# A change to a kernel

A Trainium2 kernel in Tile. Each change is traced through the code before it is run; then its result is given, and at the end why.

## The inputs

From the reference program:

~~~python
D_MODEL = 1024
BATCH = 1
SEQ = 512
DEPTH = 2
N_MIXERS = 2
N_CONV = (DEPTH + 1) // 2
N_ATTN = DEPTH // 2
CONV_WIDTH = 31
N_HEADS = 8
HEAD_DIM = D_MODEL // (2 * N_HEADS)
V_DIM = 2 * HEAD_DIM
Q_BLOCK = 128
NUM_BUCKETS = 32
MAX_EXACT = NUM_BUCKETS // 2
MAX_DISTANCE = 128
D_FF = int(math.ceil(8 * D_MODEL / 3 / 256) * 256)
PLE_DIM = 256
EPS = 1e-6
kernel_name = "hybrid_conformer_diffattn_trunk"
_drawn_inputs = setup_inputs
def setup_inputs(seed: int = 0) -> dict:
    key = jax.random.key(seed)
    ks = iter(jax.random.split(key, 64))
    f32 = jnp.float32
    def nrm(shape, scale):
        return jax.random.normal(next(ks), shape, f32) * scale
    def gain(shape):
        return 1.0 + nrm(shape, 0.05)
    D = D_MODEL
    return {
        "x": nrm((BATCH, SEQ, D), 1.0),
        "p": nrm((DEPTH, BATCH, SEQ, PLE_DIM), 1.0),
        "conv_norm_g": gain((N_CONV, D)),
        "conv_w_pw1": nrm((N_CONV, D, 2 * D), D ** -0.5),
        "conv_b_pw1": nrm((N_CONV, 2 * D), 0.02),
        "conv_dw_w": nrm((N_CONV, CONV_WIDTH, D), CONV_WIDTH ** -0.5),
        "conv_dw_b": nrm((N_CONV, D), 0.02),
        "conv_ln_g": gain((N_CONV, D)),
        "conv_ln_b": nrm((N_CONV, D), 0.02),
        "conv_w_pw2": nrm((N_CONV, D, D), D ** -0.5),
        "conv_b_pw2": nrm((N_CONV, D), 0.02),
        "attn_norm_g": gain((N_ATTN, D)),
        "attn_w_qkv": nrm((N_ATTN, D, 3 * D), D ** -0.5),
        "attn_q_norm_g": gain((N_ATTN, HEAD_DIM)),
        "attn_k_norm_g": gain((N_ATTN, HEAD_DIM)),
        "attn_lambda_q1": nrm((N_ATTN, HEAD_DIM), 0.1),
        "attn_lambda_k1": nrm((N_ATTN, HEAD_DIM), 0.1),
        "attn_lambda_q2": nrm((N_ATTN, HEAD_DIM), 0.1),
        "attn_lambda_k2": nrm((N_ATTN, HEAD_DIM), 0.1),
        "attn_sub_norm_g": gain((N_ATTN, V_DIM)),
        "attn_w_o": nrm((N_ATTN, D, D), D ** -0.5),
        "rel_bias": nrm((NUM_BUCKETS, N_HEADS), 0.5),
        "ffn_norm_g": gain((DEPTH, D)),
        "ffn_w_gate": nrm((DEPTH, D, D_FF), D ** -0.5),
        "ffn_w_up": nrm((DEPTH, D, D_FF), D ** -0.5),
        "ffn_w_down": nrm((DEPTH, D_FF, D), D_FF ** -0.5),
        "ple_norm_g": gain((DEPTH, D)),
        "ple_w_gate": nrm((DEPTH, D, D), D ** -0.5),
        "ple_w_proj": nrm((DEPTH, PLE_DIM, D), PLE_DIM ** -0.5),
    }
def setup_inputs(seed=0):
    import zlib
    import numpy as np
    out = dict(_drawn_inputs(seed))
    spreads = {}
    factors = {'conv_b_pw1': 3.077,
     'conv_ln_b': 3.371,
     'attn_q_norm_g': 3.123,
     'attn_k_norm_g': 3.233,
     'attn_lambda_k1': 2.939,
     'attn_lambda_k2': 4.573,
     'attn_sub_norm_g': 2.749,
     'ple_norm_g': 5.69}
    for name, (base, spread) in spreads.items():
        noise = np.random.default_rng([zlib.crc32(name.encode()), seed]).standard_normal(out[name].shape)
        drawn = base * np.exp(spread * noise) if base else spread * noise
        out[name] = __import__('jax').numpy.asarray(drawn.astype(out[name].dtype))
    for name, factor in factors.items():
        out[name] = (out[name] * factor).astype(out[name].dtype)
    return out
~~~

## The kernel

This version passes the check below. Lines that stand in the diff are not repeated here, as marked.

~~~python
import math
from functools import partial
from contextlib import ExitStack
import numpy as np
import concourse.bass as bass
import concourse.tile as tile
from concourse import mybir
from concourse._compat import with_exitstack
from concourse.masks import make_identity
F32 = mybir.dt.float32
F32R = mybir.dt.float32r
AF = mybir.ActivationFunctionType
ALU = mybir.AluOpType
AX = mybir.AxisListType
PSUM = bass.MemoryType.PSUM
DRAM = bass.MemoryType.DRAM
P = 128
S = 512
D = 1024
NC = D // P
NH = 8
DH = 64
KW = 31
DFF = 2816
FC = DFF // P
PARTS = [(0, 8), (8, 8), (16, 6)]
EPS = 1e-6
LAMBDA_INIT = 0.8 - 0.6 * math.exp(-0.3 * 1)
NEG = -1.0e30
RW = 640
VEC = {}
_at = 0
# ... lines 33 to 50 stand in the diff
    psum = ctx.enter_context(tc.tile_pool(name="ps", bufs=1, space=PSUM))
    dram = ctx.enter_context(tc.tile_pool(name="dr", bufs=1, space=DRAM))
    uid = [0]
    def sb(shape, tag, bufs, dt=F32):
        uid[0] += 1
        return pool.tile(shape, dt, tag=tag, name=f"{tag}_{uid[0]}", bufs=bufs)
    def ps(tag, bufs, shape=(P, S)):
        uid[0] += 1
        return psum.tile(list(shape), F32, tag=tag, name=f"{tag}_{uid[0]}", bufs=bufs)
    mm = lambda: ps("mm", 4)
    sc = lambda: ps("sc", 2)
    tp = lambda: ps("tp", 2)
    wk = lambda dt=F32, shape=(P, S): sb(list(shape), "wk", 4, dt)
# ... lines 64 to 82 stand in the diff
        hi = sb([P, 1024], "whi", 4, F32R)
        lo = sb([P, 1024], "wlo", 4, F32R)
        for k in range(pieces):
            cut = slice(k * n // pieces, (k + 1) * n // pieces)
            nc.sync.dma_start(raw[:, cut], wts[i, :, cut])
# ... lines 88 to 94 stand in the diff
        T.matmul(acc, al, bh, start=first, stop=False)
        T.matmul(acc, ah, bl, start=False, stop=False)
        return T.matmul(acc, ah, bh, start=False, stop=last)
# ... lines 98 to 104 stand in the diff
        V.scalar_tensor_tensor(lo, src, scale, f(hi), ALU.mult, ALU.subtract)
    class Norm:
        def __init__(self, g, acc_engine=None):
            self.g, self.u, self.acc = g, [], sb([P, S], "acc", 1)
            self.eng = acc_engine or G
        def chunk(self, c):
            hi = sb([P, S], f"A{2 * c}", 1, F32R)
            lo = sb([P, S], f"A{2 * c + 1}", 1, F32R)
            split_scaled(h[c], col(self.g, c), hi, lo)
            self.u.append((hi, lo))
            if c == 0:
                A.activation(self.acc, h[c], AF.Square)
            else:
                sq = wk()
                A.activation(sq, h[c], AF.Square)
                self.eng.tensor_tensor(self.acc, self.acc, sq, ALU.add)
        def columns(self):
            t = tp()
# ... lines 123 to 131 stand in the diff
    def rsqrt_cols(src, n, inv):
        v = sb([P, 8], "v8", 2)
        last_v[0] = V.tensor_scalar(v[:, :n], src, inv, EPS, ALU.mult, ALU.add)
# ... lines 135 to 141 stand in the diff
            ident.unsqueeze(1).to_broadcast([P, 4, P]),
# ... lines 143 to 148 stand in the diff
    norm = Norm("conv_g")
    def load(c):
        return lambda: nc.sync.dma_start(h[c], xT[c])
    w0 = weight(pieces=2, between=(load(0),))
    norm.chunk(0)
    w1 = weight(pieces=2, between=(load(1), load(2)))
# ... lines 155 to 183 stand in the diff
            step()
        A.copy(o, acc)
        return o
    y = []
# ... lines 188 to 195 stand in the diff
        acc = mm()
        for k in range(NC):
# ... lines 198 to 223 stand in the diff
        a, b = PE_TAPS[c], PE_TAPS[c] + POOL_TAPS[c]
        pacc = wk()
        for j in range(a, b):
            if j == a:
                A.activation(pacc, tap(j), AF.Identity, scale=wt(c, j), bias=col("dw_b", c))
            else:
# ... lines 230 to 245 stand in the diff
    def moments(c):
        if c == 0:
            t = sums["first"] = tp()
            T.matmul(t, ones, y[0], start=True, stop=True)
            A.activation(shift[0], t[0:1, :], AF.Copy, scale=-1.0 / P)
            V.scalar_tensor_tensor(shift[1], t[0:1, :], -1.0 / P, f(shift[0]), ALU.mult, ALU.subtract)
        if c < SHIFT:
            V.scalar_tensor_tensor(y[c], sums["first"], -1.0 / P, y[c], ALU.mult, ALU.add)
        if c < SHIFT - 1:
            return
        for i in range(SHIFT) if c == SHIFT - 1 else (c,):
            if i == 0:
                sums["sq"] = tp()
            if i == 1:
                sums["mean"] = tp()
            sq = wk()
            A.activation(sq, y[i], AF.Square)
            if i > 0:
                T.matmul(sums["mean"], ones, y[i], start=(i == 1), stop=(i == NC - 1))
            last_moment[0] = T.matmul(sums["sq"], ones, sq, start=(i == 0), stop=(i == NC - 1))
# ... lines 266 to 272 stand in the diff
        if c > 0:
            pg = half(wg)
            pe_taps(c - 1)
            pa = half(wa)
        tg, ta = big(), big()
        V.tensor_tensor(tg, pg, rb, ALU.mult)
        A.activation(tg, tg, AF.Sigmoid, bias=col("b_pw1", 8 + c))
        V.tensor_tensor(ta, pa, rb, ALU.mult)
# ... lines 281 to 290 stand in the diff
            moments(0)
        elif c > 3:
# ... lines 293 to 302 stand in the diff
    for at, t in ((4, sums["mean"]), (0, sums["sq"])):
        for b in range(4):
            V.tensor_tensor_reduce(
                out=junk[:, b * P : (b + 1) * P], in0=t[:, b * P : (b + 1) * P], in1=ident,
                scale=1.0 / D, scalar=0.0, op0=ALU.mult, op1=ALU.add, accum_out=vs[:, at + b : at + b + 1],
# ... lines 308 to 314 stand in the diff
        for c in range(NC):
            if c < 3:
                V.tensor_tensor(y[c], y[c], drow, ALU.add)
# ... lines 318 to 329 stand in the diff
            if c < NC:
                V.tensor_tensor(y[c], y[c], lrow, ALU.mult)
                A.activation(y[c], y[c], AF.Silu, scale=col("ln_g", c), bias=col("ln_b", c))
                z.append((sb([P, S], f"A{2 * c}", 1, F32R), sb([P, S], f"A{2 * c + 1}", 1, F32R)))
# ... lines 334 to 344 stand in the diff
                    before(k)
                for w_, a_ in zip(ws, accs):
                    mm3(a_, wpart(w_, k), src[k], k == 0, k == n_in - 1)
                    if after:
                        after()
            for i in range(g):
                consume(m + i, accs[i])
            m += g
    norm = Norm("ffn_g0")
# ... lines 354 to 360 stand in the diff
            hid = []
            for i in range(n):
                wg, wu = weight(), weight()
# ... lines 364 to 369 stand in the diff
                    rb = norm.rows()
                tg, tu = big(), big()
                V.tensor_tensor(tg, pg, rb, ALU.mult)
                A.activation(tg, tg, AF.Silu)
                V.tensor_tensor(tu, pu, rb, ALU.mult)
                V.tensor_tensor(tu, tu, tg, ALU.mult)
                hl = sb([P, 2, S], f"B{i}", 1, F32R)
                A.copy(hl[:, 0], tu)
                V.tensor_tensor(hl[:, 1], tu, f(hl[:, 0]), ALU.subtract)
                hid.append((hl[:, 0], hl[:, 1]))
            def add(m, acc):
                V.tensor_tensor(h[m], acc, h[m], ALU.add)
# ... lines 382 to 403 stand in the diff
    oh = sb([33, RW], "C0", 2)
    nc.scalar.dma_start(oh, onehot)
    brow = sb([NH, RW], "C1", 2)
    for k in range(2):
        t = tp()
        T.matmul(t[0:NH, 0 : RW // 2], rl, oh[:, k * (RW // 2) : (k + 1) * (RW // 2)], start=True, stop=True)
        V.tensor_copy(brow[:, k * (RW // 2) : (k + 1) * (RW // 2)], t[0:NH, 0 : RW // 2])
    scr = dram.tile([NH, RW], F32, tag="scr", name="scr")
    nc.scalar.dma_start(scr, brow)
    def bias(hd):
        b = sb([P, S], "bias", 2)
        nc.scalar.dma_start(b, bass.AP(scr.tensor, scr.offset + hd * RW, [[1, P], [1, S]]))
        return b
    lv = wk(F32, (P, 4, DH))
    nc.scalar.dma_start(lv, bass.AP(lamv.tensor, lamv.offset, [[0, P], [DH, 4], [1, DH]]))
    V.tensor_tensor(lv[:, 0:2], lv[:, 0:2], lv[:, 2:4], ALU.mult)
    lam = sb([P, 4], "lam", 1)
    V.tensor_reduce(out=lam[:, 0:2], in_=lv[:, 0:2], op=ALU.add, axis=AX.X)
    A.activation(lam[:, 0:2], lam[:, 0:2], AF.Exp)
    V.tensor_tensor(lam[:, 2:3], lam[:, 1:2], lam[:, 0:1], ALU.subtract)
    V.tensor_scalar(lam[:, 3:4], lam[:, 2:3], -LAMBDA_INIT, None, ALU.add)
    mlam = lam[:, 3:4]
    gains = sb([P, 2], "gains", 1)
    V.tensor_scalar(gains[:, 0:1], col("q_g"), float(DH) ** -0.5, None, ALU.mult)
# ... lines 428 to 435 stand in the diff
            for j in range(2)
        ]
    def tokens(ws, tb, between=()):
        acc = mm()
        for k in range(NC):
            a = tuple(t[:, tb * P : (tb + 1) * P] for t in u[k])
            mm3(acc, a, ws[k], k == 0, k == NC - 1)
            if k < len(between) and between[k]:
                between[k]()
        if rcol[0] is None:
            r = sb([P, 4], "rcol", 1)
            V.tensor_copy(r, norm.columns())
# ... lines 448 to 472 stand in the diff
        q3 = q.rearrange("p (g d) -> p g d", g=8)
# ... lines 474 to 489 stand in the diff
            biases[hd] = bias(hd)
# ... lines 491 to 520 stand in the diff
        n = (qb + 1) * P
        t = tp()
        for k in range(qb + 1):
            T.transpose(t[:, k * P : (k + 1) * P], w_[:, k * P : (k + 1) * P], ident)
        hi, lo = sb([P, S], "wth", 2, F32R), sb([P, S], "wtl", 2, F32R)
        A.copy(hi[:, :n], t[:, :n])
        V.tensor_tensor(lo[:, :n], t[:, :n], f(hi[:, :n]), ALU.subtract)
        state[hd, qb] = hi, lo
    oacc = {}
    osb = {}
    def stage_a(hd, qb):
        if qb % 2 == 0:
            oacc[hd, qb // 2] = mm()
        o = oacc[hd, qb // 2][:, (qb % 2) * 2 * P : (qb % 2 + 1) * 2 * P]
        hi, lo = state[hd, qb]
        for k in range(qb + 1):
            cut = slice(k * P, (k + 1) * P)
            T.matmul(o, hi[:, cut], val[hd, k], start=(k == 0), stop=False)
# ... lines 539 to 545 stand in the diff
            V.tensor_tensor(half, t4[:, :, 0], half, ALU.add)
        if qb == 3:
            o_ = osb[hd]
            sq = wk()
# ... lines 550 to 556 stand in the diff
    def stage_o(hd):
        t = tp()
        for i in range(4):
            T.transpose(t[:, i * P : (i + 1) * P], osb[hd][:, i * P : (i + 1) * P], ident)
        hi = sb([P, S], f"A{2 * hd}", 1, F32R)
        lo = sb([P, S], f"A{2 * hd + 1}", 1, F32R)
        split_scaled(t, gains[:, 1:2], hi, lo)
# ... lines 564 to 584 stand in the diff
        if stages:
            n, s = stages.pop(0)
# ... lines 587 to 605 stand in the diff
        pp.append(project(ph, m, w, o, step))
    def heads_until(k):
        while done[0] <= k:
            step()
    norm = Norm("ffn_g1")
    def add_attn(m, acc):
        V.tensor_tensor(h[m], acc, h[m], ALU.add)
        norm.chunk(m)
# ... lines 614 to 622 stand in the diff
def _moving(w):
    return w.reshape(4, 2, P, S).transpose(0, 2, 1, 3).reshape(4, P, 2 * S)
def _onehot():
    i = np.arange(RW)
    n = i - (P - 1)
    m = np.maximum(n, 1).astype(np.float32)
    large = 16 + (np.log(m / np.float32(16)) / np.float32(math.log(8)) * np.float32(16)).astype(np.int32)
    b = np.where(n < 16, np.maximum(n, 0), np.minimum(large, 31))
    oh = np.zeros((33, RW), np.float32)
    keep = n >= 0
    oh[b[keep], i[keep]] = 1.0
    oh[32, ~keep] = NEG
    return oh
def _layout(a):
    def pad(t):
        return np.concatenate([t, np.zeros(t.shape[:2] + (1024 - t.shape[2],), t.dtype)], 2) if t.shape[2] < 1024 else t
    tiles = []
    pw1 = _stationary(a["conv_w_pw1"][0])
    for c in range(NC):
        tiles += [pw1[8 + c], pw1[c]]
    def proj(i):
        t = _stationary(a["ple_w_proj"][i])
        return [t[4 * j : 4 * j + 4].transpose(1, 0, 2).reshape(P, 1024) for j in range(2)]
    def ffn(i):
        g, u = _stationary(a["ffn_w_gate"][i]), _stationary(a["ffn_w_up"][i])
        r = []
        for f0, n in PARTS:
            for c in range(f0, f0 + n):
                r += [g[c], u[c]]
            r += list(pad(_stationary(a["ffn_w_down"][i][f0 * P : (f0 + n) * P])))
        return r
    tiles += proj(0)
    tiles += list(_stationary(a["conv_w_pw2"][0]))
# ... lines 656 to 672 stand in the diff
        "conv_g": a["conv_norm_g"][0], "b_pw1": a["conv_b_pw1"][0], "dw_b": a["conv_dw_b"][0],
        "ln_g": a["conv_ln_g"][0], "ln_b": a["conv_ln_b"][0], "b_pw2": a["conv_b_pw2"][0],
        "attn_g": a["attn_norm_g"][0], "ffn_g0": a["ffn_norm_g"][0], "ffn_g1": a["ffn_norm_g"][1],
# ... lines 676 to 687 stand in the diff
        "lamv": np.stack([a[f"attn_lambda_{n}"][0] for n in ("q1", "q2", "k1", "k2")]),
    }
def kernel(**inputs):
    import concourse.bacc as bacc
    from concourse.bass_utils import run_bass_kernel_spmd
    arrays = {k: np.ascontiguousarray(v) for k, v in _layout({k: np.asarray(v) for k, v in inputs.items()}).items()}
    nc = bacc.Bacc("TRN2", target_bir_lowering=False, num_devices=1)
    ins = {
        k: nc.dram_tensor(f"in_{k}", v.shape, mybir.dt.from_np(v.dtype), kind="ExternalInput").ap()
        for k, v in arrays.items()
    }
    out = nc.dram_tensor("out_t", (NC, P, S), F32, kind="ExternalOutput").ap()
    with tile.TileContext(nc, schedule_with_timeline_sim=True) as tc:
        trunk(tc, *ins.values(), out)
    r = run_bass_kernel_spmd(nc, [{f"in_{k}": v for k, v in arrays.items()}], core_ids=[0])
    got = np.asarray(r.results[0]["out_t"])
    return np.ascontiguousarray(got.reshape(D, S).T)[None]
~~~

## The check

Each version is built for the chip and then run in the instruction-level simulator with its race detector on. The run must end, and the outputs must be finite and agree with the reference within bounds. A version can fail by a data race, a semaphore race, a deadlock, NaN or inf, wrong values, a read of memory that it has not written, or a refusal by the build. The simulator fills memory that was never written with NaN and refuses most reads of bytes that still belong to an earlier tile. Tile gives a tile its slot at its first write; tiles of one tag take their slots in the order in which the code first writes them, while other ready work may be reordered; a deadlock over slots is found when the kernel is built.

## Change 1, to the kernel above

~~~diff
--- before.py
+++ after.py
@@ -33,18 +33,30 @@
 for _n, _c in (
     ("conv_g", 8), ("b_pw1", 16), ("dw_b", 8), ("ln_g", 8), ("ln_b", 8), ("b_pw2", 8),
     ("attn_g", 8), ("ffn_g0", 8), ("ffn_g1", 8), ("ple_g0", 8), ("ple_g1", 8),
-    ("sub_g", 1), ("q_g", 1), ("k_g", 1), ("dw_w", 8 * KW),
+    ("sub_g", 1), ("q_g", 1), ("k_g", 1),
 ):
     VEC[_n] = (_at, _c)
     _at += _c
 NV = _at
-N_PW1, N_PROJ, N_PW2, N_PLE, N_V, N_QK, N_WO = 16, 2, 8, 8, 8, 16, 8
-N_FFN = sum(2 * n + NC for _, n in PARTS)
 SHIFT = 2
-PE_TAPS = (0, 5, 5, 6, 6, 7, 10, 18)
-POOL_TAPS = (12, 11, 11, 11, 11, 11, 10, 5)
+WARM = 9
+ZW = 3
+ALONE = (7,)
+CUTS = 2
+PE_TAPS = (0, 7, 3, 8, 3, 4, 1, 14)
+POOL_TAPS = (8, 10, 12, 8, 14, 14, 11, 7)
+TAPS = [(c, j) for c in range(NC) for j in range(0, PE_TAPS[c], 4)]
+KDUP = "A"
+HALVES = slice(0, DH), slice(DH, P)
+LT = 2
+LA = 3
+SQ_ACT = True
+PACK = True
+E1 = True
+GLO = 1
+QKV = (("q", 0, (0, 0, 0, 0)), ("v", 0, (0, 0, 0, 0)), ("q", 1, (2, 2, 2, 2)), ("q", 2, (0, 1, 1, 2)), ("v", 1, (1, 1, 1, 1)), ("q", 3, (2, 2, 2, 2)))
 @with_exitstack
-def trunk(ctx, tc, xT, pT, wts, vec, rel, onehot, lamv, out):
+def trunk(ctx, tc, xT, pT, wts, diag, dww, vec, rel, onehot, lamv, out):
     nc = tc.nc
     V, A, G, T = nc.vector, nc.scalar, nc.gpsimd, nc.tensor
     pool = ctx.enter_context(tc.tile_pool(name="sb", bufs=1))
@@ -64,19 +76,24 @@
     big = lambda dt=F32, shape=(P, S): sb(list(shape), "big", 5, dt)
     f = lambda ap: ap.bitcast(F32)
     vt = sb([P, NV], "vec", 1)
-    NVA = VEC["dw_w"][0]
-    nc.scalar.dma_start(vt[:, :NVA], vec[:, :NVA])
+    nc.scalar.dma_start(vt, vec)
     def col(name, i=0):
         a, _ = VEC[name]
         return vt[:, a + i : a + i + 1]
     ident = sb([P, P], "ident", 1)
     make_identity(nc, ident)
-    ones = sb([P, P], "ones", 1)
-    V.memset(ones, 1.0)
+    ones_r = sb([P, P], "ones", 1, F32R)
+    ones = f(ones_r)
+    t = wk()[:, 0:P]
+    V.memset(t, 1.0)
+    V.tensor_copy(ones_r, t)
     mhalf = sb([P, 8], "mhalf", 1)
     V.memset(mhalf, -0.5)
+    t = tp()
+    for k in range(WARM):
+        T.matmul(t[:, 0:P], ident, ones, start=True, stop=True)
     wnext = [0]
-    def weight(n=1024, pieces=1, between=()):
+    def weight(n=1024, pieces=1, between=(), eng=V):
         i = wnext[0]
         wnext[0] += 1
         raw = sb([P, 1024], "wraw", 2)
@@ -88,7 +105,7 @@
             if k < len(between):
                 between[k]()
             A.copy(hi[:, cut], raw[:, cut])
-            V.tensor_tensor(lo[:, cut], raw[:, cut], f(hi[:, cut]), ALU.subtract)
+            eng.tensor_tensor(lo[:, cut], raw[:, cut], f(hi[:, cut]), ALU.subtract)
         return hi, lo
     def mm3(acc, a, b, first, last):
         (ah, al), (bh, bl) = a, b
@@ -98,7 +115,7 @@
     def wpart(w, k):
         return tuple(t[:, k * P : (k + 1) * P] for t in w)
     def both(t):
-        return t[0], t[1]
+        return t[:, 0], t[:, 1]
     h = [sb([P, S], f"h{c}", 1) for c in range(NC)]
     def split_scaled(src, scale, hi, lo):
         A.activation(hi, src, AF.Copy, scale=scale)
@@ -123,9 +140,11 @@
             for b in range(4):
                 T.matmul(t[:, b : b + 1], self.acc[:, b * P : (b + 1) * P], ones[:, 0:1], start=True, stop=True)
             return rsqrt_cols(t[:, 0:4], 4, 1.0 / D)
+        def diagonal(self):
+            self.dg = diagonal(self.columns())
         def rows(self):
             r = sb([P, S], "rb", 1)
-            A.copy(r, to_rows(self.columns()))
+            A.copy(r, spread(self.dg))
             return r
     last_v = [None]
     last_pow = [None]
@@ -135,7 +154,7 @@
         r = sb([P, 8], "r8", 2)
         last_pow[0] = G.tensor_tensor(r[:, :n], v[:, :n], mhalf[:, :n], ALU.pow)
         return r[:, :n]
-    def to_rows(r):
+    def diagonal(r):
         dg = wk()
         V.tensor_tensor(
             dg.rearrange("p (b t) -> p b t", b=4),
@@ -143,6 +162,8 @@
             r.unsqueeze(2).to_broadcast([P, 4, P]),
             ALU.mult,
         )
+        return dg
+    def spread(dg):
         t = tp()
         T.matmul(t, ones, dg, start=True, stop=True)
         return t
@@ -155,29 +176,25 @@
     pairs = [(w1, w0)]
     for c in range(3, NC):
         load(c)()
-    nc.sync.dma_start(vt[:, NVA:], vec[:, NVA:])
+    dwt = sb([P, NC * KW], "C4", 2)
+    nc.sync.dma_start(dwt, dww)
     for c in range(1, NC):
         norm.chunk(c)
-    NPE = max(PE_TAPS)
-    dwh = sb([P, NC, NPE], "dwh", 1, F32R)
-    dwl = sb([P, NC, NPE], "dwl", 1, F32R)
-    dww = vt[:, VEC["dw_w"][0] : VEC["dw_w"][0] + NC * KW].rearrange("p (c j) -> p c j", c=NC)[:, :, 0:NPE]
-    A.copy(dwh, dww)
-    V.tensor_tensor(dwl, dww, f(dwh), ALU.subtract)
-    def pfeatures(layer):
-        raw = sb([P, 1024], "wraw", 2)
-        nc.sync.dma_start(raw, pT[layer])
-        hi, lo = sb([P, 1024], "C1", 2, F32R), sb([P, 1024], "C2", 2, F32R)
-        A.copy(hi, raw)
-        V.tensor_tensor(lo, raw, f(hi), ALU.subtract)
-        return hi, lo
+    def pfeatures(layer, parts):
+        for k, (hi, lo) in enumerate(parts):
+            raw = sb([P, 1024], "wraw", 2)[:, :S]
+            nc.sync.dma_start(raw, pT[layer, :, k * S : (k + 1) * S])
+            A.copy(hi, raw)
+            (G if layer == 0 else V).tensor_tensor(lo, raw, f(hi), ALU.subtract)
+        return parts
+    ph = pfeatures(0, [(sb([P, S], t, 2, F32R), sb([P, S], t, 2, F32R)) for t in ("wth", "wtl")])
     def project(ph, m, w, o, step=lambda: None):
         acc = mm()
         for k in range(2):
             mm3(
                 acc,
                 wpart(w, 2 * (m % 4) + k),
-                tuple(t[:, k * S : (k + 1) * S] for t in ph),
+                ph[k],
                 k == 0,
                 k == 1,
             )
@@ -188,8 +205,6 @@
     PAD = KW - 1
     ups = {}
     accs = {}
-    dgs = [0]
-    parts = {}
     last_tap = [None]
     rb = None
     def half(w):
@@ -198,26 +213,23 @@
             mm3(acc, wpart(w, k), norm.u[k], k == 0, k == NC - 1)
         return acc
     def wt(c, j):
-        return col("dw_w", c * KW + j)
+        return dwt[:, c * KW + j : c * KW + j + 1]
     def pe_taps(c):
         acc = accs[c] = sc() if c < NC - 2 else mm()
         if not PE_TAPS[c]:
             return
-        uh, ul = parts[c]
         for j in range(PE_TAPS[c]):
-            if j % 2 == 0:
-                dg = sb([P, 4, P], f"D{dgs[0] % 8}", 1, F32R)
-                dgs[0] += 1
-            dh, dl = dg[:, j % 2 * 2], dg[:, j % 2 * 2 + 1]
-            A.activation(dh, ident, AF.Copy, scale=f(dwh[:, c, j : j + 1]))
-            A.activation(dl, ident, AF.Copy, scale=f(dwl[:, c, j : j + 1]))
-            last_tap[0] = mm3(
-                acc, (dh, dl), (uh[:, j : j + S], ul[:, j : j + S]),
-                j == 0, j == PE_TAPS[c] - 1 and c < SHIFT,
+            if j % 4 == 0:
+                n = min(4, PE_TAPS[c] - j)
+                dg = sb([P, 4, P], f"D{TAPS.index((c, j)) % 6}", 1)
+                nc.sync.dma_start(dg[:, :n], diag[TAPS.index((c, j)), :, :n])
+            last_tap[0] = T.matmul(
+                acc, dg[:, j % 4], ups[c][:, j : j + S],
+                start=(j == 0), stop=(j == PE_TAPS[c] - 1 and c < SHIFT),
             )
         if c >= SHIFT:
-            T.matmul(acc, one1, shift[0], start=False, stop=False)
-            last_tap[0] = T.matmul(acc, one1, shift[1], start=False, stop=True)
+            T.matmul(acc, ones_r[0:1, :], shift[0], start=False, stop=False)
+            last_tap[0] = T.matmul(acc, ones_r[0:1, :], shift[1], start=False, stop=True)
     def other_taps(c):
         up, acc = ups[c], accs[c]
         tap = lambda j: up[:, j : j + S]
@@ -230,16 +242,18 @@
                 pr = sb([P, S], f"C{2 + j % 2}", 2)
                 A.activation(pr, tap(j), AF.Copy, scale=wt(c, j))
                 G.tensor_tensor(pacc, pacc, pr, ALU.add)
-        if not a:
-            V.tensor_scalar(acc, tap(b), wt(c, b), None, ALU.mult)
+        yc = sb([P, S], f"B{c}", 1)
+        alone = c in ALONE
+        sum_ = yc if alone else acc
+        if alone or not a:
+            V.tensor_scalar(sum_, tap(b), wt(c, b), None, ALU.mult)
             b += 1
         for j in range(b, KW):
-            V.scalar_tensor_tensor(acc, tap(j), wt(c, j), acc, ALU.mult, ALU.add)
-        yc = sb([P, S], f"B{c}", 1)
-        V.tensor_tensor(yc, acc, pacc, ALU.add)
+            V.scalar_tensor_tensor(sum_, tap(j), wt(c, j), sum_, ALU.mult, ALU.add)
+        if alone and a:
+            V.tensor_tensor(yc, yc, acc, ALU.add)
+        V.tensor_tensor(yc, sum_, pacc, ALU.add)
         y.append(yc)
-    one1 = sb([1, P], "one1", 1, F32R)
-    A.copy(one1, ones[0:1, :])
     shift = sb([1, S], "bias", 2, F32R), sb([1, S], "bias", 2, F32R)
     sums = {}
     last_moment = [None]
@@ -266,7 +280,9 @@
     for c in range(NC):
         wa, wg = pairs[c]
         if c == 0:
-            pg, pa = half(wg), half(wa)
+            pg = half(wg)
+            norm.diagonal()
+            pa = half(wa)
             rb = norm.rows()
         if c + 1 < NC:
             pairs.append((weight(), weight())[::-1])
@@ -281,10 +297,6 @@
         up = ups[c] = sb([P, S + PAD], f"C{c % 2}", 2)
         G.memset(up[:, :PAD], 0.0)
         V.scalar_tensor_tensor(up[:, PAD:], ta, col("b_pw1", c), tg, ALU.add, ALU.mult)
-        if PE_TAPS[c]:
-            parts[c] = sb([P, S + PAD], "wth", 2, F32R), sb([P, S + PAD], "wtl", 2, F32R)
-            A.copy(parts[c][0], up)
-            V.tensor_tensor(parts[c][1], up, f(parts[c][0]), ALU.subtract)
         if c > 0:
             other_taps(c - 1)
         if c == 2:
@@ -293,10 +305,10 @@
             with tc.issue_after(last_tap[0].ins):
                 moments(c - 3)
     pe_taps(NC - 1)
+    other_taps(NC - 1)
     with tc.issue_after(last_tap[0].ins):
         moments(NC - 3)
         moments(NC - 2)
-    other_taps(NC - 1)
     moments(NC - 1)
     vs = sb([P, 8], "v8", 2)
     junk = wk()
@@ -308,7 +320,7 @@
             )
     V.tensor_tensor(vs[:, 4:8], vs[:, 4:8], vs[:, 4:8], ALU.mult)
     V.tensor_tensor(vs[:, 0:4], vs[:, 0:4], vs[:, 4:8], ALU.subtract)
-    lrow = to_rows(rsqrt_cols(vs[:, 0:4], 4, 1.0))
+    lrow = spread(diagonal(rsqrt_cols(vs[:, 0:4], 4, 1.0)))
     with tc.issue_after(last_v[0].ins), tc.issue_after(last_pow[0].ins):
         drow = wk()
         A.mul(drow, sums["mean"], -1.0 / D)
@@ -318,12 +330,18 @@
             else:
                 G.tensor_tensor(y[c], y[c], drow, ALU.add)
     pp = []
-    ph = pfeatures(0)
     for m in range(NC):
         if m % 4 == 0:
             w = weight()
         with tc.issue_after((last_tap if m < 4 else last_moment)[0].ins):
-            pp.append(project(ph, m, w, sb([P, S], f"D{m}", 1)))
+            if m < 6:
+                o = sb([P, S], f"D{m}", 1)
+            elif m == 6:
+                o2 = sb([P, 2, S], "C4", 2)
+                o = o2[:, 0]
+            else:
+                o = o2[:, 1]
+            pp.append(project(ph, m, w, o))
     z = []
     with tc.manual_schedule(engines={V.engine, A.engine}):
         for c in range(NC + 2):
@@ -334,11 +352,11 @@
                 A.copy(z[c][0], y[c])
             if c >= 2:
                 V.tensor_tensor(z[c - 2][1], y[c - 2], f(z[c - 2][0]), ALU.subtract)
-    def linear(n_in, src, consume, group0=1, before=None, after=None):
+    def linear(n_in, src, consume, group0=1, before=None, after=None, first=0):
         m = 0
         while m < NC:
             g = group0 if m == 0 else 1
-            ws = [weight(n_in * P) for _ in range(g)]
+            ws = [weight(n_in * P, eng=G if m == 0 and i >= g - first else V) for i in range(g)]
             accs = [mm() for _ in range(g)]
             for k in range(n_in):
                 if before:
@@ -354,7 +372,7 @@
     def add_conv(m, acc):
         V.scalar_tensor_tensor(h[m], acc, col("b_pw2", m), h[m], ALU.add, ALU.add)
         norm.chunk(m)
-    linear(NC, z, add_conv, 3)
+    linear(NC, z, add_conv, 3, first=ZW)
     def ffn(norm, after):
         rb = None
         for at, (f0, n) in enumerate(PARTS):
@@ -364,6 +382,8 @@
                 pg, pu = mm(), mm()
                 for k in range(NC):
                     mm3(pg, wpart(wg, k), norm.u[k], k == 0, k == NC - 1)
+                if rb is None:
+                    norm.diagonal()
                 for k in range(NC):
                     mm3(pu, wpart(wu, k), norm.u[k], k == 0, k == NC - 1)
                 if rb is None:
@@ -382,22 +402,35 @@
                 if at == len(PARTS) - 1:
                     after.chunk(m)
             linear(n, hid, add, 2)
-    def ple(norm, pp, after):
-        rb = []
-        def gate(m, acc):
-            if not rb:
-                rb.append(norm.rows())
-            t = big()
-            V.tensor_tensor(t, acc, rb[0], ALU.mult)
+    def ple(norm, pp, after, last_cuts=1):
+        def sums(m, cuts=1):
+            w = weight()
+            for i in range(cuts):
+                cut = slice(i * S // cuts, (i + 1) * S // cuts)
+                acc = mm()[:, cut]
+                for k in range(NC):
+                    mm3(acc, wpart(w, k), tuple(t[:, cut] for t in norm.u[k]), k == 0, k == NC - 1)
+                yield m, acc, cut
+        def gate(m, acc, cut):
+            t = big()[:, cut]
+            V.tensor_tensor(t, acc, rb[:, cut], ALU.mult)
             A.activation(t, t, AF.Sigmoid)
-            V.tensor_tensor(t, t, pp[m], ALU.mult)
-            V.tensor_tensor(h[m], h[m], t, ALU.add)
-            after(m)
-        linear(NC, norm.u, gate)
+            V.tensor_tensor(t, t, pp[m][:, cut], ALU.mult)
+            V.tensor_tensor(h[m][:, cut], h[m][:, cut], t, ALU.add)
+            after(m, cut)
+        first = list(sums(0))
+        norm.diagonal()
+        second = list(sums(1))
+        rb = norm.rows()
+        for part in first + second:
+            gate(*part)
+        for m in range(2, NC):
+            for part in sums(m, last_cuts if m == NC - 1 else 1):
+                gate(*part)
     n2 = Norm("ple_g0")
     ffn(norm, n2)
     norm = Norm("attn_g")
-    ple(n2, pp, norm.chunk)
+    ple(n2, pp, lambda m, cut: norm.chunk(m))
     rl = sb([33, NH], "rl", 1)
     V.memset(rl, 1.0)
     nc.scalar.dma_start(rl[0:32, :], rel)
@@ -428,8 +461,8 @@
     V.tensor_scalar(gains[:, 1:2], col("sub_g"), 1.0 - LAMBDA_INIT, None, ALU.mult)
     u = norm.u
     rcol = [None]
-    def slab():
-        ws = [weight() for _ in range(4)]
+    def slab(n=0):
+        ws = [weight(eng=G if i < n else V) for i in range(4)]
         return [
             tuple(t[:, j * S : (j + 1) * S] for t in ws[k])
             for k in range(4)
@@ -448,25 +481,26 @@
             rcol[0] = r
         return acc, rcol[0][:, tb : tb + 1]
     val = {}
-    for s in range(2):
-        ws = slab()
-        for tb in range(4):
-            acc, r = tokens(ws, tb)
-            vt_ = sb([P, 4, 2, P], f"B{4 * s + tb}", 1, F32R)
-            a3 = acc.rearrange("p (h d) -> p h d", h=4)
-            A.activation(vt_[:, :, 0, :], a3, AF.Copy, scale=r)
-            V.scalar_tensor_tensor(vt_[:, :, 1, :], a3, r, f(vt_[:, :, 0, :]), ALU.mult, ALU.subtract)
-            for i in range(4):
-                val[4 * s + i, tb] = vt_[:, i].rearrange("p a d -> p (a d)")
+    def values(s, ws, tb, between):
+        acc, r = tokens(ws, tb, between)
+        vt_ = sb([P, 4, 2, P], f"B{4 * s + tb}", 1, F32R)
+        a3 = acc.rearrange("p (h d) -> p h d", h=4)
+        A.activation(vt_[:, :, 0, :], a3, AF.Copy, scale=r)
+        V.scalar_tensor_tensor(vt_[:, :, 1, :], a3, r, f(vt_[:, :, 0, :]), ALU.mult, ALU.subtract)
+        for i in range(4):
+            val[4 * s + i, tb] = vt_[:, i].rearrange("p a d -> p (a d)")
     qk = {}
     def unit(pair, ws, tb, between):
         if tb == 0:
-            qk[pair] = [sb([P, 2, S], f"C{i}", 2, F32R) for i in range(4)]
+            qk[pair] = [sb([P, 2, S], f"C{i}", 2, F32R) for i in range(5)]
         acc, r = tokens(ws, tb, between)
         q = big()
         A.activation(q, acc, AF.Copy, scale=r)
         sq = wk()
-        G.tensor_tensor(sq, q, q, ALU.mult)
+        if SQ_ACT:
+            A.activation(sq, acc, AF.Square, scale=r)
+        else:
+            G.tensor_tensor(sq, q, q, ALU.mult)
         ss = sb([P, 8], "v8", 2)
         V.tensor_reduce(out=ss, in_=sq.rearrange("p (g d) -> p g d", g=8), op=ALU.add, axis=AX.X)
         rs = rsqrt_cols(ss, 8, 1.0 / DH)
@@ -474,16 +508,29 @@
         G.tensor_tensor(q3, q3, rs.unsqueeze(2).to_broadcast([P, 8, DH]), ALU.mult)
         return pair, tb, q
     def unit_end(pair, tb, q):
-        qh, ql, kh, kl = qk[pair]
         t = tp()
         for i in range(4):
             T.transpose(t[:, i * P : (i + 1) * P], q[:, i * P : (i + 1) * P], ident)
         t4 = t.rearrange("p (h c t) -> p h c t", h=2, c=2)
-        for c, g, hi, lo in ((0, gains[:, 0:1], qh, ql), (1, col("k_g"), kh, kl)):
-            cut = slice(tb * P, (tb + 1) * P)
-            A.activation(hi[:, :, cut], t4[:, :, c], AF.Copy, scale=g)
-            V.scalar_tensor_tensor(lo[:, :, cut], t4[:, :, c], g, f(hi[:, :, cut]), ALU.mult, ALU.subtract)
+        cut = slice(tb * P, (tb + 1) * P)
+        qs, ks, kl = qk[pair][0:2], qk[pair][2:4], qk[pair][4]
+        qg, kg = gains[:, 0:1], col("k_g")
+        for c in range(2):
+            own, other = HALVES[c], HALVES[1 - c]
+            A.activation(qs[c][own, :, cut], t4[own, :, 0], AF.Copy, scale=qg[own])
+            A.activation(ks[c][own, :, cut], t4[own, :, 1], AF.Copy, scale=kg[own])
+            if KDUP == "A":
+                A.activation(ks[c][other, :, cut], t4[own, :, 1], AF.Copy, scale=kg[own])
+            else:
+                G.tensor_copy(ks[c][other, :, cut], f(ks[c][own, :, cut]))
+        for c in range(2):
+            own, other = HALVES[c], HALVES[1 - c]
+            V.scalar_tensor_tensor(
+                qs[c][other, :, cut], t4[own, :, 0], qg[own], f(qs[c][own, :, cut]), ALU.mult, ALU.subtract)
+            V.scalar_tensor_tensor(
+                kl[own, :, cut], t4[own, :, 1], kg[own], f(ks[c][own, :, cut]), ALU.mult, ALU.subtract)
     biases = {}
+    stats = {}
     state = {}
     def stage_s(hd, qb):
         if qb == 0:
@@ -491,30 +538,33 @@
         b = biases[hd]
         n = (qb + 1) * P
         brev = bass.AP(b.tensor, b.offset + (S - 1) - (S - n), [list(b.ap[0]), [-1, n]])
-        qh, ql, kh, kl = qk[hd // 2]
+        qs, ks, kl = qk[hd // 2][0:2], qk[hd // 2][2:4], qk[hd // 2][4]
         i = hd % 2
-        es, st = [], sb([P, 8], "st", 4)
+        if qb == 0:
+            stats[hd] = sb([P, 4, 6], "st", 3)
+        es, st = [], stats[hd][:, qb]
         for c in range(2):
-            rows = slice(c * DH, (c + 1) * DH)
+            own = HALVES[c]
             cut = slice(qb * P, (qb + 1) * P)
-            acc = sc()
-            mm3(
-                acc[:, :n],
-                (qh[rows, i, cut], ql[rows, i, cut]),
-                (kh[rows, i, 0:n], kl[rows, i, 0:n]),
-                True, True,
-            )
-            e = big()
+            if not PACK or n > S // 2:
+                acc = sc()
+            elif c == 0:
+                both = sc()
+                acc = both[:, : S // 2]
+            else:
+                acc = both[:, S // 2 :]
+            T.matmul(acc[:, :n], qs[c][:, i, cut], ks[c][:, i, 0:n], start=True, stop=False)
+            T.matmul(acc[:, :n], qs[c][own, i, cut], kl[own, i, 0:n], start=False, stop=True)
+            e = sb([P, S], ("acc", "rb")[qb % 2], 1) if c and E1 else big()
             V.tensor_tensor_reduce(
                 out=e[:, :n], in0=acc[:, :n], in1=brev, scale=-1.0, scalar=3.0e38,
                 op0=ALU.add, op1=ALU.min, accum_out=st[:, c : c + 1],
             )
             A.activation(e[:, :n], e[:, :n], AF.Exp, scale=-1.0, bias=st[:, c : c + 1], accum_out=st[:, 2 + c : 3 + c])
             es.append(e)
-        V.reciprocal(st[:, 4:6], st[:, 2:4])
-        V.tensor_tensor(st[:, 6:7], st[:, 5:6], mlam, ALU.mult)
-        V.tensor_scalar(es[1][:, :n], es[1][:, :n], st[:, 6:7], None, ALU.mult)
-        V.scalar_tensor_tensor(es[0][:, :n], es[0][:, :n], st[:, 4:5], es[1][:, :n], ALU.mult, ALU.add)
+        V.reciprocal(st[:, 4:5], st[:, 3:4])
+        V.scalar_tensor_tensor(st[:, 5:6], st[:, 4:5], mlam, st[:, 2:3], ALU.mult, ALU.mult)
+        V.scalar_tensor_tensor(es[0][:, :n], es[1][:, :n], st[:, 5:6], es[0][:, :n], ALU.mult, ALU.add)
         state[hd, qb] = es[0]
     def stage_t(hd, qb):
         w_ = state[hd, qb]
@@ -539,7 +589,7 @@
             T.matmul(o[:, 0:P], lo[:, cut], val[hd, k][:, 0:P], start=False, stop=(k == qb))
         if qb % 2 == 1:
             if qb == 1:
-                osb[hd] = sb([P, S], f"D{hd}", 1)
+                osb[hd] = sb([P, S], f"D{hd % 6}", 1)
             half = osb[hd][:, (qb // 2) * 2 * P : (qb // 2 + 1) * 2 * P].rearrange("p (a d) -> p a d", a=2)
             t4 = oacc[hd, qb // 2].rearrange("p (a c d) -> p a c d", a=2, c=2)
             A.copy(half, t4[:, :, 1])
@@ -550,7 +600,12 @@
             A.activation(sq, o_, AF.Square)
             ss = sb([P, 8], "v8", 2)
             V.tensor_reduce(out=ss[:, 0:4], in_=sq.rearrange("p (g d) -> p g d", g=4), op=ALU.add, axis=AX.X)
+            r0 = sb([P, 4], "r0", 2)
+            V.reciprocal(r0, stats[hd][:, :, 2])
+            V.tensor_tensor(ss[:, 0:4], ss[:, 0:4], r0, ALU.mult)
+            V.tensor_tensor(ss[:, 0:4], ss[:, 0:4], r0, ALU.mult)
             rs = rsqrt_cols(ss[:, 0:4], 4, 1.0 / P)
+            V.tensor_tensor(rs, rs, r0, ALU.mult)
             o3 = o_.rearrange("p (g d) -> p g d", g=4)
             G.tensor_tensor(o3, o3, rs.unsqueeze(2).to_broadcast([P, 4, P]), ALU.mult)
     ot = {}
@@ -564,21 +619,26 @@
         ot[hd] = (hi, lo)
     todo = [(hd, qb) for hd in range(NH) for qb in range(4)]
     stages = []
-    for n in range(len(todo) + 3):
-        for stage, at in ((stage_s, n), (stage_t, n - 2), (stage_a, n - 3)):
+    for n in range(len(todo) + LA):
+        for stage, at in ((stage_s, n), (stage_t, n - LT), (stage_a, n - LA)):
             if 0 <= at < len(todo):
                 stages.append((n, partial(stage, *todo[at])))
     def take(n):
         got, stages[:n] = [s for _, s in stages[:n]], []
         return got
     waiting = None
-    for pair in range(4):
-        ws = slab()
+    for what, at, pace in QKV:
+        ws = slab(GLO if at > 0 else 0)
         for tb in range(4):
-            between = take(6) if 4 * pair + tb > 4 else [None] * 6
+            between = take(3 * pace[tb])
+            between += [None] * (6 - len(between))
             if waiting:
                 between.append(partial(unit_end, *waiting))
-            waiting = unit(pair, ws, tb, between)
+                waiting = None
+            if what == "v":
+                values(at, ws, tb, between)
+            else:
+                waiting = unit(at, ws, tb, between)
     unit_end(*waiting)
     done = [0]
     def step():
@@ -587,19 +647,19 @@
             s()
         else:
             n = 99
-        while done[0] < NH and (n - 6) // 4 > done[0]:
+        while done[0] < NH and (n - LA - 3) // 4 > done[0]:
             stage_o(done[0])
             done[0] += 1
-    ph = pfeatures(1)
+    ph = pfeatures(1, [both(sb([P, 2, S], t, 2, F32R)) for t in ("C0", "C1")])
     pp = []
     for m in range(NC):
         if m % 4 == 0:
             w = weight()
         step()
-        if m < 4:
-            o = sb([P, S], f"D{m}", 1)
+        if m < 2:
+            o = sb([P, S], f"D{m + 2}", 1)
         elif m % 2 == 0:
-            o2 = sb([P, 2, S], "C0" if m == 4 else "C3", 2)
+            o2 = sb([P, 2, S], f"C{m // 2 + 1}", 2)
             o = o2[:, 0]
         else:
             o = o2[:, 1]
@@ -614,9 +674,9 @@
     linear(NC, ot, add_attn, 2, heads_until, step)
     n2 = Norm("ple_g1")
     ffn(norm, n2)
-    def store(m):
-        nc.sync.dma_start(out[m], h[m])
-    ple(n2, pp, store)
+    def store(m, cut):
+        nc.sync.dma_start(out[m][:, cut], h[m][:, cut])
+    ple(n2, pp, store, CUTS)
 def _stationary(w):
     k, n = w.shape
     return w.reshape(k // P, P, n // P, P).transpose(2, 1, 0, 3).reshape(n // P, P, k)
@@ -656,17 +716,24 @@
     tiles += ffn(0)
     tiles += list(_stationary(a["ple_w_gate"][0]))
     qkv = a["attn_w_qkv"][0]
-    for s in range(2):
-        tiles += list(_moving(qkv[:, 2 * D + s * S : 2 * D + (s + 1) * S]))
-    for pr in range(4):
-        cols = []
-        for hd in (2 * pr, 2 * pr + 1):
-            cols += [qkv[:, hd * P : (hd + 1) * P], qkv[:, D + hd * P : D + (hd + 1) * P]]
-        tiles += list(_moving(np.concatenate(cols, 1)))
+    for what, at, _ in QKV:
+        if what == "v":
+            slab = qkv[:, 2 * D + at * S : 2 * D + (at + 1) * S]
+        else:
+            cols = []
+            for hd in (2 * at, 2 * at + 1):
+                cols += [qkv[:, hd * P : (hd + 1) * P], qkv[:, D + hd * P : D + (hd + 1) * P]]
+            slab = np.concatenate(cols, 1)
+        tiles += list(_moving(slab))
     tiles += proj(1)
     tiles += list(_stationary(a["attn_w_o"][0]))
     tiles += ffn(1)
     tiles += list(_stationary(a["ple_w_gate"][1]))
+    dw = a["conv_dw_w"][0].reshape(KW, NC, P)
+    diag = np.zeros((len(TAPS), P, 4, P), dw.dtype)
+    for i, (c, j) in enumerate(TAPS):
+        for k in range(min(4, PE_TAPS[c] - j)):
+            diag[i, np.arange(P), k, np.arange(P)] = dw[j + k, c]
     def chunks(v):
         return v.reshape(-1, P).T
     vecs = {
@@ -676,12 +743,13 @@
         "ple_g0": a["ple_norm_g"][0], "ple_g1": a["ple_norm_g"][1], "sub_g": a["attn_sub_norm_g"][0],
         "q_g": np.tile(a["attn_q_norm_g"][0], 2), "k_g": np.tile(a["attn_k_norm_g"][0], 2),
     }
-    cols = [chunks(vecs[n]) for n in VEC if n != "dw_w"]
-    cols.append(a["conv_dw_w"][0].T.reshape(NC, P, KW).transpose(1, 0, 2).reshape(P, NC * KW))
+    cols = [chunks(vecs[n]) for n in VEC]
     return {
         "xT": a["x"][0].T.reshape(NC, P, S),
         "pT": a["p"][:, 0].transpose(0, 2, 1).reshape(2, 2, P, S).transpose(0, 2, 1, 3).reshape(2, P, 2 * S),
         "wts": np.stack(tiles),
+        "diag": diag,
+        "dww": dw.transpose(2, 1, 0).reshape(P, NC * KW),
         "vec": np.concatenate(cols, 1),
         "rel": a["rel_bias"],
         "onehot": _onehot(),
~~~

### Trace

1. The diff in order.
 - Constants: `dw_w` leaves `VEC`; new tap splits, `TAPS`, `QKV` and flags.
 - `trunk` gains `diag` and `dww`.
 - `ones_r` is F32R with `ones` as its F32 view; `WARM` matmuls go into a `tp` bank.
 - `weight` gains `eng`; `both` slices dim 1.
 - `rows` splits into `diagonal` and `spread`.
 - `dwt` sits in tag C4. Layer 0 features move to `wth`/`wtl`.
 - PE taps use DMA-loaded diagonals in D0..D5; `ALONE` sums chunk 7 in SBUF; `other_taps(7)` moves up.
 - `pp` 6 and 7 go to C4; `linear` gains `first`; `ple` is rewritten with column cuts.
 - QKV order, `qk` packing, two-matmul scores, `PACK`, `E1`, deferred softmax division, `osb` in D{hd % 6}; layer 1 `pp` tags; host layout.

2. Arguments and host data. `_layout` returns `xT, pT, wts, diag, dww, vec, rel, onehot, lamv`, the order of `trunk`. `dw.transpose(2, 1, 0)` gives column `c*KW+j`, as `wt` reads. The `QKV` loop stacks slabs in the order in which `slab` consumes them. These close.

3. PE taps. `TAPS` has 2+1+2+1+1+1+4 = 12 entries for c=1..7, so D0..D5 are used twice. For c=2, n=3: the DMA fills `dg[:, :3]`, and j=0..2 read only those. For c=7, j=12 fills two blocks and reads two. Chunk 0 returns with `acc` unwritten; does a read meet it? `not a` makes `V.tensor_scalar(acc, ...)` the first write. For c=6 a single tap has start true, and the two `ones_r[0:1, :]` matmuls finish the group. `shift` comes from `moments(0)` at c=2, before `pe_taps(2)` at c=3.

4. Chunk 7. `sum_` is `yc`; `tensor_scalar` writes it before every accumulation, then `acc` is added, then `pacc`. Each VectorE instruction has at most one PSUM tensor. `acc` holds the 14 taps and the shift, so `moments(7)` sees shifted data.

5. Norm rows. Every `rows` call must follow `diagonal`: conv calls it between `half(wg)` and `half(wa)`, `ffn` under the same `rb is None`, `ple` between `sums(0)` and `sums(1)`. The method's bare name `diagonal` resolves to the enclosing function. In `ple`, `gate` reads `rb` only after it is bound. In the last chunk each half has its own `mm` bank and its own start.

6. Slots over time. `wth`/`wtl` hold both layer 0 feature halves until the projections, and stage_t uses them only later. C4 order: `dwt`, `o2`, four `qk` tiles, a layer 1 `o2`. With two slots, `qk[0]` needs `dwt` gone, after conv, and `qk[1]` needs layer 0's `o2` gone, after `ple`. `qk[2]` needs pair 0's last score, n=7, which runs in q1; `qk[3]` needs n=15, which runs in v1. Its first write is `unit_end(3,0)` in q3, so the order is consistent.

7. Score schedule by hand. Entries are one for n=0, one for n=1, two for n=2, then three each. Q1 takes 24: tb=3 runs n=7's `stage_a`, n=8, and n=9's first two. n=8 is head 2, pair 1, still being built. Does it read unwritten blocks? It needs block 0, written by `unit_end(1,0)` in tb=1; n=9 needs block 1, written in tb=2. In q3, n=24 and n=25 (head 6) fall in tb=3 likewise. Head 4's first `stage_a`, n=19, comes after v1, so `val[4, 0]` exists. `between` reaches at most seven entries, below eight.

8. Score arithmetic. `qs[c]` holds q-hi in its own half and q-lo in the other; `ks[c]` holds k-hi in both. One 128-row matmul gives qh·kh + ql·kh, the second adds qh·kl. Cross-half writes start at partition 0 or 64, and the inputs of each instruction share a start. In `PACK`, does component 1's start spoil component 0? Component 0's group is complete, and a start clears bits, not data (the Trainium skill, "PSUM — Partial Sum Buffer"). Its VectorE read precedes in code and touches the same tile, whose bank accesses Tile orders.

9. Softmax. `st[:,5]` is mlam·s0/s1, so the result is s0 times the former one. `ss` is multiplied by r0 twice before eps is added, and `rs` by r0 after; the division is restored exactly, block g against query block g. `stats` spans at most two heads with three slots.

10. `E1` tags. `acc` is read by `columns` in the first `tokens`, before any score. `Norm("ffn_g1")` first writes `acc` in `add_attn(0)`, after the stages are drained. `rb` is free after `ple`. `big` holds three `es[0]` and one `q`, four of five.

11. `osb[6]` reuses D0. The first `step` pops n=25, (25-6)//4 = 4, so stage_o for heads 0..3 is emitted there; `osb[6]` is written at n=28. Layer 1 `pp` D2 and D3 also follow that step.

12. Space in bytes per partition: wraw 8192, whi and wlo 32768, h 16384, acc 2048, A 32768, wk 8192, big 10240, rb 2048, C0..C4 40960, wth/wtl 8192, D 12288, B 32768, bias 4096: 210944. Small tiles: vec 396, ident and ones 1024, mhalf 32, v8 and r8 128, rl 32, lam 16, gains 8, rcol 16, st 288, r0 32: 1972. Total 212916 against 208 KiB = 212992. The margin is 76 bytes unpadded; with every small tile rounded to 32 bytes the sum is 213024, over by 32. The Trainium skill's SBUF page gives the usable size only as about 208 KiB, so no certain refusal follows, but this is a real risk.

13. Remaining: GpSimd's new splits read and write SBUF only. The WARM result is never read, and its bank is started afresh later.

14. No wrong index, cycle or unwritten read was found. The riskiest new access is head 2's score inside q1, closed by `unit_end(1,0)` two blocks earlier. The fine space margin is the main doubt. A pass is forecast.

Verdict before the run: it passes the check (chance of passing: 73 in 100).

### Result

The version was refused by the build.

~~~text
ValueError: Not enough space for pool "sb" with 208.03125 kb per partition, max_allocated=0 in MemoryType.SB. There was 207.8740234375 kb per partition left
  Pool allocated at kernel.py:62
  line 769, in kernel: trunk(tc, *ins.values(), out)
~~~

## Trying a fix

Step 12 already counted this: its rounded 213024 bytes are the message's 208.03125 kb for pool "sb". The 207.8740234375 kb left are 212863 bytes, so 161 are missing. The new `st` and `r0` tiles add 352; a repair must free six 32-byte units, with small tiles costing least.

~~~diff
--- before.py
+++ after.py
@@ -432,5 +432,5 @@
     norm = Norm("attn_g")
     ple(n2, pp, lambda m, cut: norm.chunk(m))
-    rl = sb([33, NH], "rl", 1)
+    rl = wk(F32, (33, NH))
     V.memset(rl, 1.0)
     nc.scalar.dma_start(rl[0:32, :], rel)
@@ -451,5 +451,5 @@
     nc.scalar.dma_start(lv, bass.AP(lamv.tensor, lamv.offset, [[0, P], [DH, 4], [1, DH]]))
     V.tensor_tensor(lv[:, 0:2], lv[:, 0:2], lv[:, 2:4], ALU.mult)
-    lam = sb([P, 4], "lam", 1)
+    lam = sb([P, 8], "lam", 1)
     V.tensor_reduce(out=lam[:, 0:2], in_=lv[:, 0:2], op=ALU.add, axis=AX.X)
     A.activation(lam[:, 0:2], lam[:, 0:2], AF.Exp)
@@ -457,5 +457,5 @@
     V.tensor_scalar(lam[:, 3:4], lam[:, 2:3], -LAMBDA_INIT, None, ALU.add)
     mlam = lam[:, 3:4]
-    gains = sb([P, 2], "gains", 1)
+    gains = lam[:, 4:6]
     V.tensor_scalar(gains[:, 0:1], col("q_g"), float(DH) ** -0.5, None, ALU.mult)
     V.tensor_scalar(gains[:, 1:2], col("sub_g"), 1.0 - LAMBDA_INIT, None, ALU.mult)
@@ -542,5 +542,5 @@
         i = hd % 2
         if qb == 0:
-            stats[hd] = sb([P, 4, 6], "st", 3)
+            stats[hd] = sb([P, 4, 6], "st", 2)
         es, st = [], stats[hd][:, qb]
         for c in range(2):
@@ -601,5 +601,5 @@
             ss = sb([P, 8], "v8", 2)
             V.tensor_reduce(out=ss[:, 0:4], in_=sq.rearrange("p (g d) -> p g d", g=4), op=ALU.add, axis=AX.X)
-            r0 = sb([P, 4], "r0", 2)
+            r0 = sb([P, 4], "r0", 1)
             V.reciprocal(r0, stats[hd][:, :, 2])
             V.tensor_tensor(ss[:, 0:4], ss[:, 0:4], r0, ALU.mult)
~~~

Savings are 96 for `st` and 32 each for `r0`, `rl` and `gains`: 212832 bytes, 31 below the limit. `stats[hd]` is last read at n=4hd+6, before `stats[hd + 2]` is written at 4hd+8, so two slots suffice. `r0` never overlaps another, and `rl` ends before `lv`. `gains` uses columns apart from `lam`. The risk is a later fault that the refusal hid, since nothing has yet been simulated. Chance of passing: 80 in 100.

The patched version passed the check.

The run confirms that the four small savings together bring the pool within its room, and the simulated check then passes; the patched version was not run on a chip. No saving was tested alone. The patch cures the overrun. It gives up one "st" slot and one "r0" slot, which may cost some overlap. The cause's "add 352" is gross: "st" existed before as four slots of 32 bytes, so the net growth is 224.

## Why change 1 failed

The deciding rule is the capacity in the build's message: the slots of pool "sb", each rounded up to 32 bytes, must fit in the room left. The Trainium skill's SBUF page gives the usable size as about 208 KiB.

The largest growth is `dwt = sb([P, NC * KW], "C4", 2)`, 8192 bytes with the `qk` tiles. Two D tags, `dwh`, `dwl`, `one1` and the vec columns give back 6752, and the four `wth`/`wtl` slots, now without the `PAD` columns, give back 512. With the net 224 of `st` and `r0`, the pool grows by 1152 bytes, from 211872, which was within the room, to 213024.

On a chip. The build refuses this version, so no program exists and nothing reaches a chip.

The trace in hindsight. Step 12 went wrong. It formed the right total, "with every small tile rounded to 32 bytes the sum is 213024, over by 32", and then closed with "no certain refusal follows", because the usable size was only approximate. It set the unpadded 212916 beside the padded sum without settling that slots are padded. `lam`, `gains`, `rcol`, `r0` and `vec` are where rounding adds its 108 bytes.

224 KiB less 16 KiB is 212992, which the padded sum exceeds. The room was smaller still, so even 212916 does not fit and the "margin is 76 bytes" did not exist. Step 14 then forecast a pass over the one number that failed.

Steps 2 to 11 and 13 concern matters that the refusal did not report on. The patched version kept the lines that they trace, apart from the "st" and "r0" slot counts and the homes of `rl` and `gains`, and it passed the check.

To carry over. When a change adds tags or slots to a nearly full SBUF pool, or enlarges a tile in it, total every slot with each small tile rounded up to 32 bytes, and treat a sum above 224 KiB less the 16 KiB scratch as a refusal. Treat a margin of some tens of bytes below it as unproved, since the room here was 129 bytes smaller.
